# A change to a kernel

A Trainium2 kernel in raw Bass. Each change is traced through the code before it is run; then its result is given, and at the end why.

## The inputs

From the reference program:

~~~python
D_MODEL = 1024
BATCH = 1
SEQ = 512
DEPTH = 2
HEAD_DIM = 64
MIX_WIDTH = D_MODEL
ATT_Q_HEADS = (MIX_WIDTH // 2) // HEAD_DIM
ATT_KV_HEADS = 2
ATT_GROUP = ATT_Q_HEADS // ATT_KV_HEADS
ATT_WIDTH = ATT_Q_HEADS * HEAD_DIM
ATT_KV_WIDTH = ATT_KV_HEADS * HEAD_DIM
WINDOW = 128
BLOCK = 128
RWKV_HEADS = (MIX_WIDTH // 4) // HEAD_DIM
RWKV_WIDTH = RWKV_HEADS * HEAD_DIM
DECAY_LORA = 64
ICLR_LORA = 64
GATE_LORA = 128
RWKV_GN_EPS = 64e-5
CONV_WIDTH = MIX_WIDTH - ATT_WIDTH - RWKV_WIDTH
CONV_K = 3
ATT_PROJ_WIDTH = ATT_WIDTH + 2 * ATT_KV_WIDTH
RWKV_SIZES = (RWKV_WIDTH, RWKV_WIDTH, RWKV_WIDTH, DECAY_LORA, ICLR_LORA, GATE_LORA)
RWKV_PROJ_WIDTH = 3 * RWKV_WIDTH + DECAY_LORA + ICLR_LORA + GATE_LORA
CONV_PROJ_WIDTH = 3 * CONV_WIDTH
PROJ_WIDTH = ATT_PROJ_WIDTH + RWKV_PROJ_WIDTH + CONV_PROJ_WIDTH
D_FF = 2816
N_MOD = 9
EPS = 1e-6
DEPTH_2 = 1
DSA_PATTERNS = ((128, 1), (512, 4), (2048, 16))
DSA_GROUPS = 3
DSA_HEADS = 8
DSA_HEAD_DIM = 64
DSA_BLOCK = 128
def setup_inputs(seed=0):
    out = dict(first_inputs(seed))
    for name, value in second_inputs(seed + 1).items():
        if name != "x":
            out[name + "_2"] = value
    return out
def setup_inputs(seed=0):
    import zlib
    import numpy as np
    out = dict(_drawn_inputs(seed))
    spreads = {}
    factors = {'att_q_gain': 6.126,
     'att_k_gain': 6.606,
     'att_sinks': 3.67,
     'rwkv_w_w2': 8.0,
     'rwkv_a0': 3.192,
     'rwkv_a_w2': 3.246,
     'rwkv_gn_w': 3.021,
     'rwkv_gn_b': 8.0,
     'gdn_norm_w_2': 6.229,
     'w_up_a_2': 2.825}
    for name, (base, spread) in spreads.items():
        noise = np.random.default_rng([zlib.crc32(name.encode()), seed]).standard_normal(out[name].shape)
        drawn = base * np.exp(spread * noise) if base else spread * noise
        out[name] = jnp.asarray(drawn.astype(out[name].dtype))
    for name, factor in factors.items():
        out[name] = (out[name] * factor).astype(out[name].dtype)
    return out
~~~

## The kernel

This version passes the check below. Parts that the changes do not touch are left out, as marked.

~~~python
import math
from contextlib import ExitStack
import concourse.bass as bass
from concourse import mybir
F32 = mybir.dt.float32
F32R = mybir.dt.float32r
ALU = mybir.AluOpType
ACT = mybir.ActivationFunctionType
AX = mybir.AxisListType
P = 128
T = 512
D = 1024
KD = D // P
DFF = 2816
NF = DFF // P
HALF = NF // 2
DEPTH = 2
NMOD = 9
EPS = 1e-6
WIDE = 2 * KD * P
TALL = HALF * P
ADA_COLS = 256
ADA_PIECES = NMOD * D // ADA_COLS
ADA_FIRST = 2 * D // ADA_COLS
ADA_REST = 2 * ADA_PIECES - ADA_FIRST
ADA_SLOTS = {(0, 0, "up"): (0, 11), (0, 0, "down"): (11, 8), (0, 1, "up"): (19, 11), (0, 1, "down"): (30, 8),
             (1, 0, "up"): (38, 11), (1, 0, "down"): (49, 8), (1, 1, "up"): (57, 7)}
ADA_BEFORE_MIX = 38
# ... lines 29 to 50 left out
        self.low, self.up, self.more = low, up, more
# ... lines 52 to 62 left out
        self.eng, self.sem, self.n = eng, sem, 0
# ... lines 64 to 70 left out
NB = T // P
# ... lines 72 to 79 left out
SQ_ADDS = 5
# ... lines 81 to 83 left out
LAYERS = DEPTH
# ... lines 85 to 99 left out
GD_ITEMS = (("values", 0), ("values", 1), ("values", 2), ("values", 3), ("decays", 0), ("keys", 0), ("keys", 1), ("decays", 1),
            ("keys", 2), ("keys", 3), ("decays", 2), ("decays", 3))
def program(nc, w, out):
# ... lines 103 to 121 left out
    with ExitStack() as ctx:
        def sb(name, shape, dt=F32):
            return ctx.enter_context(nc.sbuf_tensor(name, shape, dt))
        def sem(name):
            return ctx.enter_context(nc.semaphore(name))
        h = sb("h", [P, KD, T])
        hn_hi = sb("hn_hi", [P, KD, T], F32R)
        hn_lo_at = -(-nc.sbuf_base // 32) * 32
        hn_lo = sb("hn_lo", [P, KD, T], F32R)
        w_raw = sb("w_raw", [P, 2, WIDE])
        w_hi_at = -(-nc.sbuf_base // 32) * 32
        w_hi = sb("w_hi", [P, 2, WIDE], F32R)
        w_lo = sb("w_lo", [P, 2, WIDE], F32R)
        arena_at = -(-nc.sbuf_base // 32) * 32
        sb("arena", [P, ARENA + 8])
        ones = sb("ones", [P, P])
        eps = sb("eps", [P, 1])
        rstd_at = -(-nc.sbuf_base // 32) * 32
        rstd = sb("rstd", [P, T])
        tmp_at = -(-nc.sbuf_base // 32) * 32
        tmp = sb("tmp", [P, 2, T])
# ... lines 143 to 146 left out
        norm_gain = sb("norm_gain", [P, KD])
        roots = sb("roots", [P, NB])
        head_roots = sb("head_roots", [P, 2, NB, 2])
        out_gain = sb("out_gain", [P, KD])
# ... lines 151 to 158 left out
        def tiles(name, first, count, shape=None, dt=F32):
# ... lines 160 to 163 left out
        act_hi = place("act_hi", [P, HALF, T], F32R)
        act_lo = place("act_lo", [P, HALF, T], F32R)
        silu = place("silu", [P, 2, T])
        act_f = place("act_f", [P, 2, T])
# ... lines 168 to 176 left out
        shift = tiles("shift", 32, 2)
# ... lines 178 to 261 left out
        ident = sb("ident", [P, P])
# ... lines 263 to 287 left out
        ps = ctx.enter_context(nc.psum_tensor("ps", [P, 8, T], F32))
        main = [[ps[:, 2 * s + t] for t in range(2)] for s in range(2)]
# ... lines 290 to 300 left out
        small = [ps[:, 4 + s] for s in range(4)]
# ... lines 302 to 403 left out
        first_done = sem("first_done")
# ... lines 405 to 424 left out
        w_lo_ready = sem("w_lo_ready")
        piece_done = sem("piece_done")
        act_evac = sem("act_evac")
        dve_evac = sem("dve_evac")
        act_f_ready = sem("act_f_ready")
        act_hi_ready = sem("act_hi_ready")
        sq_ready = sem("sq_ready")
        sq_added = sem("sq_added")
        sq_summed = sem("sq_summed")
        norm_sqrt = sem("norm_sqrt")
        norm_rooted = sem("norm_rooted")
        norm_spread = sem("norm_spread")
# ... lines 437 to 442 stand in the diff
        dve_own = sem("dve_own")
        act_own = sem("act_own")
        stored = sem("stored")
        h_final = sem("h_final")
# ... lines 447 to 541 left out
        def _(pool):
# ... lines 543 to 661 left out
            def load_ada(first, last):
                for n in range(first, last):
                    if n >= 2:
                        pool.wait_ge(ada_done, ADA_FIRST + n - 1)
                    pool.dma_start(ada_w[:, n % 2], w["ada"][ADA_FIRST + n]).then_inc(ada_loaded[n % 2], 16)
            make_masks(pool)
            pool.wait_ge(ada_done, ADA_FIRST)
# ... lines 669 to 674 left out
        def dve_ada_piece(dve, ws, piece):
            for t in range(2):
                col = 2 * piece + t
                last = dve.tensor_tensor_reduce(ws[:, t], ws[:, t], c_row[:], 1.0, b_ada[:, col:col + 1], ALU.mult, ALU.add,
                                                mod[:, col:col + 1])
            last.then_inc(ada_done, 1)
        def dve_ada_first(dve, q):
            dve.wait_ge(ada_first_loaded[q % 4], 16 * (q // 4 + 1))
            dve_ada_piece(dve, ada_first[:, q], q)
# ... lines 684 to 689 stand in the diff
            for b in range(NB):
                ins = pe.matmul(small[1][:, b:b + 1], squares[:, b * P:(b + 1) * P], ones[:, 0:1], start=(first and b == 0),
# ... lines 692 to 713 stand in the diff
            dve.tensor_tensor(rstd[:], sq[:, 0] if j == 1 else rstd[:], sq[:, j % 2], ALU.add).then_inc(sq_added, 1)
        def norm_square(act, n, j):
            if j >= 2:
                if n:
                    act.wait_ge(sq_added, SQ_ADDS * (n - 1) + max(1, j - 2))
                else:
# ... lines 720 to 725 stand in the diff
            act.wait_ge(sq_summed, KD + 2 * n)
            act.activation(roots[:], small[1][:, 0:NB], ACT.Sqrt, bias=eps[:], scale=1.0 / D).then_inc(norm_sqrt, 1)
            if not last:
                norm_act_out(act, n, shift)
        def norm_act_out(act, n, shift):
            for j in range(KD):
                act.wait_ge(hn_tmp, n * KD + j + 1)
                if shift is None:
                    act.activation(hn_hi[:, j], tmp[:, j % 2], ACT.Copy).then_inc(hn_hi_ready, 1)
# ... lines 735 to 747 stand in the diff
                dve.wait_ge(hn_hi_ready, n * KD + j + 1)
                if shift is None:
                    dve.tensor_tensor(hn_lo[:, j], tmp[:, j % 2], hn_hi[:, j].bitcast(F32), ALU.subtract).then_inc(hn_ready, 1)
# ... lines 751 to 757 stand in the diff
                dve.scalar_tensor_tensor(tmp[:, j % 2], h[:, j], norm_gain[:, j:j + 1], small[0], ALU.mult,
                                         ALU.mult).then_inc(hn_tmp, 1)
                if j:
                    low(j - 1)
            low(KD - 1)
        def split_act(act, piece, size):
            if size is None:
                return
            slot = piece[1]
            act.wait_ge(raw_loaded[slot], 8 * piece[0] + (16 if slot == 0 else 8))
            if not (isinstance(piece[0], int) and piece[0] < 2):
                act.wait_ge(piece_done, piece[0] - 1)
            act.activation(w_hi[:, slot, 0:size], w_raw[:, slot, 0:size], ACT.Copy).then_inc(w_hi_ready, 1)
        def split_dve(dve, piece, size):
            if size is None:
                return
            slot = piece[1]
# ... lines 775 to 777 left out
        def ahead(p0, n, size, i, odd):
            piece = p0 + i + 1
            slot = (p0 + odd + 1) % 2
# ... lines 781 to 783 left out
        def pe_piece(pe, p, slot, K, tiles, x_hi, x_lo, ready, by_k=False, weights=None):
# ... lines 785 to 789 left out
            def products(t, k):
                if t == 0:
                    ready(k)
                col = (k * tiles + t) * P
                wh, wl = w_his[:, col:col + P], w_los[:, col:col + P]
                bank = main[slot][t]
                pe.matmul(bank, wh, x_hi[:, k], start=(k == 0), stop=False)
                pe.matmul(bank, wh, x_lo[:, k], start=False, stop=False)
                return pe.matmul(bank, wl, x_hi[:, k], start=False, stop=(k == K - 1))
# ... lines 799 to 806 left out
            last.then_inc(piece_done, 1)
        def after_ffn(f):
            return 3 * (f // 2) + (1 if f % 2 == 0 else 3)
        def ffn_pe(pe, f):
            l = f // 2
            n = 3 * l + 2 * (f % 2)
# ... lines 813 to 818 stand in the diff
                    pe_piece(pe, p0 + i, (p0 + odd) % 2, KD, 2, hn_hi, hn_lo, ready,
                             by_k=isinstance(i, int) and i == 0 and half == 0)
                steps(pe, HALF, up)
                p1 = start_of["down", (f, half)]
                def down(i, odd):
                    def ready(k):
                        if k == 0:
                            pe.wait_ge(dve_evac, p1 - 1)
                        if k == HALF - 1:
                            pe.wait_ge(dve_evac, p1)
                    pe_piece(pe, p1 + i, (p1 + odd) % 2, HALF, 1, act_hi, act_lo, ready)
# ... lines 830 to 838 stand in the diff
            if f:
                norm_act(act, 3 * l + 2 * (f % 2), mods(l, mi))
            else:
                norm_act_out(act, 0, mods(l, mi))
            for half in range(2):
                p0 = start_of["up", (f, half)]
                a0 = (2 * f + half) * HALF
                def up(i, odd):
# ... lines 847 to 851 left out
                    act.wait_ge(piece_done, p0 + i + 1)
                    if not (p0 == 0 and isinstance(i, int) and i < 2):
                        act.wait_ge(dve_evac, p0 + i - 1)
                    act.activation(silu[:, s], main[s][0], ACT.Silu).then_inc(act_evac, 1)
                    act.wait_ge(act_f_ready, a0 + i + 1)
                    act.activation(act_hi[:, bass.ds(i, 1), :], act_f[:, s:s + 1], ACT.Copy).then_inc(act_hi_ready, 1)
                steps(act, HALF, up)
                p1 = start_of["down", (f, half)]
                def down(i, odd):
                    s = (p1 + odd) % 2
                    split_act(act, *ahead(p1, KD, TALL, i, odd))
                    if half and i == 0:
                        act.activation(warm[:], eps[:], ACT.Sqrt)
# ... lines 865 to 870 stand in the diff
                if half == 0:
                    steps(act, KD, down)
# ... lines 873 to 880 stand in the diff
            norm_dve(dve, own, 3 * l + 2 * (f % 2), gains[:, l, 2 * (f % 2)], mods(l, mi + 1), mods(l, mi), rstd_done=f == 0)
            for half in range(2):
                p0 = start_of["up", (f, half)]
                a0 = (2 * f + half) * HALF
                n0, n_ada = ADA_SLOTS.get((f, half, "up"), (0, 0))
                def up(i, odd, with_ada, p0=p0, a0=a0, n0=n0):
# ... lines 887 to 892 left out
                    dve.wait_ge(act_evac, p0 + i + 1)
                    if not (p0 == 0 and isinstance(i, int) and i < 2):
                        dve.wait_ge(dve_evac, p0 + i - 1)
                    dve.tensor_tensor(act_f[:, s], silu[:, s], main[s][1], ALU.mult).then_inc(act_f_ready, 1)
                    dve.wait_ge(act_f_ready, a0 + i + 1)
                    dve.wait_ge(act_hi_ready, a0 + i + 1)
                    dve.tensor_tensor(act_lo[:, bass.ds(i, 1), :], act_f[:, s:s + 1],
                                      act_hi[:, bass.ds(i, 1), :].bitcast(F32), ALU.subtract).then_inc(dve_evac, 1)
# ... lines 901 to 905 left out
                if half == 0:
                    if f == 0:
                        dve.wait_ge(ada_done, ADA_FIRST + n_ada)
                    own(dve.tensor_scalar(out_gain[:], mods(l, mi + 2), 1.0, 0.5, ALU.add, ALU.mult))
                p1 = start_of["down", (f, half)]
                d0, d_ada = ADA_SLOTS.get((f, half, "down"), (0, 0))
# ... lines 912 to 921 stand in the diff
                                             ALU.add).then_inc(dve_evac, 1)
                if d_ada or half:
                    for i in range(KD):
                        down(i, i % 2)
# ... lines 926 to 932 stand in the diff
                pe.wait_ge(att_masked, U)
            wide = P if n == 0 else 2 * P
# ... lines 935 to 961 left out
        def att_guests_pe(pe, l, at):
# ... lines 963 to 1010 left out
        def head_sums_pe(pe, bank, squares):
            heads = blk[:].rearrange("p (c i) -> p c i", c=2)[:, :, 0]
            for j in range(2):
                for n in range(NB):
                    col = 8 * j + 2 * n
# ... lines 1016 to 1023 left out
        def lora_pe(pe, l, step):
# ... lines 1025 to 1037 left out
            elif step == 2:
                pe.wait_ge(gates_ready, 4 * l + 1)
# ... lines 1040 to 1078 stand in the diff
            return narrow_pieces.index(p)
        def project_pe(pe, kind, at, n, first_wait=None, tiles=2, by_k=False):
            p0 = start_of[kind, at]
            def piece(i, odd):
                def ready(k):
                    if isinstance(i, int) and i == 0 and first_wait:
                        first_wait(k)
# ... lines 1086 to 1095 left out
        def project_act(act, kind, at, n, size, dest, group=None):
# ... lines 1097 to 1103 left out
        def project_dve(dve, kind, at, n, size, dest, group=None):
# ... lines 1105 to 1153 left out
        def dsa_guests_pe(pe, f, at):
            if f:
                if 2 <= at < 10:
                    dsa_pv_pe(pe, f - 1, at - 2)
                if 1 <= at < 9:
                    dsa_turn_pe(pe, f - 1, at - 1)
                if at < 8:
                    dsa_scores_pe(pe, f - 1, at)
                if at == 0:
                    dsa_v_pe(pe, f - 1, 11)
            if f < 3 and at >= 9:
                dsa_v_pe(pe, f, at - 1)
# ... lines 1166 to 1213 left out
        def first_evac_act(act, p, dest, group=None, func=ACT.Copy):
            act.wait_ge(first_done, narrow_at(p) + 1)
            act.activation(unshuffle(dest, group), in_order(ps[:, 0], group), func).then_inc(act_evac, 1)
        def second_evac_dve(dve, p, dest, group=None):
# ... lines 1218 to 1275 left out
        def gd_item_dve(dve, own, it):
# ... lines 1277 to 1279 left out
            if kind == "decays":
                tok = slice(n * P, (n + 1) * P)
                src = ps[:, bank].rearrange("p (j t) -> p j t", t=P)
# ... lines 1283 to 1285 left out
            else:
                dest, which = (gd_vt, 0) if kind == "values" else (gd_kt, 1)
# ... lines 1288 to 1301 left out
        def merge_bank(p0, i, odd, t):
            first = p0 == start_of["merge", 0] and isinstance(i, int) and i == 0
            return main[(p0 + odd) % 2][1 - t if first else t]
        def merge_gate(pe, p0, i, odd, ks):
            slot = (p0 + odd) % 2
            bank = merge_bank(p0, i, odd, 0)
            for k in ks:
                wh, wl = w_hi[:, slot, k * P:(k + 1) * P], w_lo[:, slot, k * P:(k + 1) * P]
                pe.matmul(bank, wh, hn_hi[:, k], start=(k == 0), stop=False)
# ... lines 1311 to 1323 stand in the diff
            for which in range(2):
                for group in range(3):
                    for n in range(NB):
                        last = pe.matmul(ps[0:8, 2 + 3 * which + group, n * P:(n + 1) * P], ds_stat[:, group, which, n], ident[:],
# ... lines 1328 to 1346 left out
            def merge(i, odd, p0, y_hi, y_lo, y_ready=None):
                p, slot = p0 + i, (p0 + odd) % 2
# ... lines 1349 to 1351 left out
                first = p0 == start_of["merge", 0] and isinstance(i, int) and i == 0
# ... lines 1353 to 1362 left out
            def y_sums():
# ... lines 1364 to 1366 left out
                for j in range(4):
                    pe.matmul(ps[:, 4 + j], blk[:], gd_kq[:, 0, j], start=True, stop=False, skip_group_check=True)
                    for hp in range(2):
                        last = pe.matmul(ps[half(hp), 4 + j], sel_head[64:72, 2 * j + hp], gd_rows[64:72, 0], start=False, stop=True,
                                         skip_group_check=True)
# ... lines 1372 to 1378 left out
            nn = 3 * LAYERS + 1
            for i in range(3):
                pe_piece(pe, p0 + i, (p0 + i) % 2, KD, 2, mg_hi, mg_lo, lambda k: None if i else pe.wait_ge(merged, k + 1), by_k=i == 0)
            p, slot = p0 + 3, (p0 + 3) % 2
            pe.wait_ge(w_lo_ready, p + 1)
            pe.wait_ge(act_evac, p - 1)
            pe.wait_ge(dve_evac, p - 1)
            for t in range(2):
                for k in range(KD):
                    col = (2 * k + t) * P
                    wh, wl = w_hi[:, slot, col:col + P], w_lo[:, slot, col:col + P]
# ... lines 1390 to 1393 left out
                    if t and k == KD - 3:
                        pe.wait_ge(sq_added, SQ_ADDS * nn)
                        token_sums(pe, rstd[:], True, False)
                        norm_sum(pe, nn, KD - 2)
                last.then_inc(piece_done if t else first_done, 1)
            norm_sum(pe, nn, KD - 1)
# ... lines 1400 to 1406 stand in the diff
                for at in range(12):
                    i = at // 2
# ... lines 1409 to 1563 left out
        def second_dve(dve, own):
# ... lines 1565 to 1569 left out
                    second_evac_dve(dve, start_of["dsa_in", f] + i, dsa_tile(f, 2 * i + 1), f)
# ... lines 1571 to 1693 left out
            def piece(i, odd):
# ... lines 1695 to 1700 left out
                dve.wait_ge(act_evac, p0 + i + 1)
                for t in range(2):
                    hj = h[:, 2 * i + t]
                    if t and i == 3:
                        last.then_inc(dve_evac, 1)
                        dve.wait_ge(piece_done, p0 + 4)
                    last = dve.tensor_tensor(hj, hj, tmp[:, s] if t == 0 else main[s][1], ALU.add)
                last.then_inc(dve_evac, 1)
# ... lines 1709 to 1715 stand in the diff
            if DILATION[group] == 1:
                return row
# ... lines 1718 to 1721 left out
            return ap.rearrange("p (a r i) -> p a r i", a=1, r=DILATION[group])
        def mix_pe(pe, l):
# ... lines 1724 to 1731 stand in the diff
            pe.wait_ge(rw_tokens_a, 3 * l + 1)
            pe.wait_ge(factors_ready, 5 * l + 1)
# ... lines 1734 to 1739 left out
            def turn(which):
                if which == 0:
                    pe.wait_ge(act_evac, p0 + MIX_TILES // 2)
# ... lines 1743 to 1746 left out
                src = rw_ed if which else rw_a
# ... lines 1748 to 1763 left out
            def out_products(i, ks, ts=(0, 1)):
                slot = (p1 + i) % 2
                for t in ts:
                    bank = out_bank(p1, i, t)
                    for k in ks:
                        col = (2 * k + t) * P
                        wh, wl = w_hi[:, slot, col:col + P], w_lo[:, slot, col:col + P]
# ... lines 1771 to 1796 left out
            pe.wait_ge(w_lo_ready, p1 + 2)
            out_products(1, OTHERS)
            pe.wait_ge(mixed_ready, v)
            for i in range(2):
                out_products(i, RECURRENT).then_inc(piece_done, 1)
# ... lines 1802 to 1810 stand in the diff
            if d.more:
                pe.wait_ge(delta_w1_ready, G)
            for a in range(2):
                n, j0 = d.block(s, a)
                if ready:
                    ready(a)
                def low(hp, j, c):
                    tok = slice(n * P + HD * c, n * P + HD * c + HD)
                    at = 256 * j
                    return pe.matmul(ps[half(c), level_bank(2 * a + hp), at:at + HD], d.low[0][half(hp), j0 + j, tok],
                                     d.low[1][half(hp), j0 + j, tok], start=True, stop=True)
                def up(hp, j, c):
# ... lines 1823 to 2253 left out
        def gd_delta_dve(dve, own):
# ... lines 2255 to 2273 left out
            for i in range(2):
                rhs_dve(dve, own, d, NB - 1, i)
# ... lines 2276 to 2282 stand in the diff
            def exps(u):
                U, pair = 8 * l + u, u % 2
                wide = P if u < 2 else 2 * P
                act.wait_ge(att_max, U + 1)
                for i in range(4):
                    g, j = i // 2, 2 * pair + i % 2
                    act.activation(att_s[:, pair, i, 0:wide], att_s[:, pair, i, 0:wide], ACT.Exp, bias=att_nm[:, pair, i:i + 1],
                                   scale=att_rq[:, u // 2, j, g:g + 1], accum_out=att_den[:, pair, i:i + 1])
                act.activation(att_es[:, pair], att_dd[:, pair], ACT.Exp).then_inc(att_exp, 1)
            def turned(u):
# ... lines 2293 to 2296 left out
                act.activation(att_p[:, 0:nk], ps[:, 4:4 + nk], ACT.Copy).then_inc(att_p_ready, 1)
# ... lines 2298 to 2378 left out
            act.activation(rw_r[:], rw_y[:], ACT.Square).then_inc(gn_squared, 1)
            act.wait_ge(gn_square_sums, v)
            act.activation(head_roots[:].rearrange("p j n h -> p (j n h)"), ps[:, 2, 0:4 * NB], ACT.Sqrt, bias=gn_eps[:],
                           scale=1.0 / HD).then_inc(gn_roots, 1)
            act.wait_ge(rw_out, v)
            act.activation(hn_hi[:, 4:6], rw_y[:], ACT.Copy).then_inc(rw_out_hi, 1)
            def out_piece(i, odd):
                s = (p1 + odd) % 2
                if i == 0:
                    act.wait_ge(raw_loaded[p1 % 2], 8 * (p1 + 2) + (16 if p1 % 2 == 0 else 8))
                    act.wait_ge(delta_o_ready, NB * v)
                    act.activation(out3_hi[:], w_raw[:, p1 % 2], ACT.Copy).then_inc(w_hi_ready, 1)
                elif i > 1:
                    split_act(act, *ahead(p1, KD // 2, WIDE, i, odd))
                if i:
# ... lines 2394 to 2399 stand in the diff
                else:
                    act.wait_ge(dve_evac, p1 + i - 1)
# ... lines 2402 to 2413 stand in the diff
                dve.wait_ge(vec_loaded, 32)
                dve.wait_ge(masks_ready, 1)
            own(dve.tensor_tensor(qk_gain[:], vcol(l, "q_gain"), vcol(l, "k_gain"), ALU.mult))
            own(dve.tensor_scalar(k_a_rest[:], vec[:, l, VEC_AT["k_a"]:VEC_AT["k_a"] + 2], -1.0, 1.0, ALU.mult, ALU.add))
            def masked(u):
# ... lines 2419 to 2425 left out
                dve.scalar_tensor_tensor(s, scores, HD ** -0.5, band[:, 2 * P - wide:].unsqueeze(1).broadcast_to([P, 4, wide]),
                                         ALU.mult, ALU.add).then_inc(att_masked, 1)
# ... lines 2428 to 2534 left out
            dve.tensor_tensor(hn_lo[:, 4:6], rw_y[:], hn_hi[:, 4:6].bitcast(F32), ALU.subtract).then_inc(mixed_ready, 1)
            def out_piece(i, odd):
                s = (p1 + odd) % 2
                if i == 0:
                    dve.wait_ge(w_hi_ready, p1 + 3)
                    dve.tensor_tensor(out3_lo[:], w_raw[:, p1 % 2], out3_hi[:].bitcast(F32), ALU.subtract).then_inc(w_lo_ready, 1)
                elif i != 1:
                    split_dve(dve, *ahead(p1, KD // 2, WIDE, i, odd))
                if i > 1:
# ... lines 2544 to 2549 stand in the diff
                    src = tmp[:, s] if t == 0 else out_bank(p1, i, 1)
                    last = dve.scalar_tensor_tensor(hj, src, out_gain[:, bass.ds(2 * i + t, 1)], hj, ALU.mult, ALU.add)
# ... lines 2552 to 2567 left out
        def _(act):
            act.wait_ge(c_row_loaded, 16)
            act.activation(c_row[:], c_row[:], ACT.Silu).then_inc(c_row_ready, 1)
            act.wait_ge(x_loaded, 16)
            act.wait_ge(const_ready, 2)
# ... lines 2573 to 2582 stand in the diff
        def _(dve):
            own = Chain(dve, dve_own)
            dve.wait_ge(small_loaded, 32)
            dve.wait_ge(c_row_ready, 1)
            for q in range(ADA_FIRST):
                if q == ADA_FIRST - 3:
# ... lines 2589 to 2592 left out
            dve.wait_ge(ada_done, ADA_FIRST)
# ... lines 2594 to 2614 left out
    col = lambda v, n: v.reshape(DEPTH, n, P).transpose(2, 0, 1)
# ... lines 2616 to 2629 left out
    col = lambda v, n: v.reshape(n, P).T
# ... lines 2631 to 2640 left out
    both = np.stack([np.cos(ang), sign * np.sin(ang)], 1).astype(f32)
# ... lines 2642 to 2710 left out
~~~

## The check

Each version is built for the chip and then run in the instruction-level simulator with its race detector on. The run must end, and the outputs must be finite and agree with the reference within bounds. A version can fail by a data race, a semaphore race, a deadlock, NaN or inf, wrong values, a read of memory that it has not written, or a refusal by the build. The simulator fills memory that was never written with NaN and refuses most reads of bytes that still belong to an earlier tile.

## Change 1, to the kernel above

~~~diff
--- before.py
+++ after.py
@@ -437,6 +437,9 @@
         hn_tmp = sem("hn_tmp")
         hn_hi_ready = sem("hn_hi_ready")
         hn_ready = sem("hn_ready")
+        tail_done = sem("tail_done")
+        tail_act = sem("tail_act")
+        tail_dve = sem("tail_dve")
         ada_first_loaded = [sem(f"ada_first_loaded{q}") for q in range(4)]
         ada_loaded = [sem("ada_loaded0"), sem("ada_loaded1")]
         ada_done = sem("ada_done")
@@ -684,6 +687,197 @@
         def dve_ada(dve, n):
             dve.wait_ge(ada_loaded[n % 2], 16 * (n // 2 + 1))
             dve_ada_piece(dve, ada_w[:, n % 2], ADA_FIRST + n)
+        def halved(n):
+            return 1 <= n <= 3 * LAYERS
+        def tail_of(n):
+            if n % 3 == 2:
+                return "mix", start_of["mix_out", (n // 3, 0)] + KD // 2 - 1
+            return "ffn", start_of["down", (2 * (n // 3) + (0 if n % 3 else -1), 1)] + KD - 1
+        def tails_before(n):
+            return sum(3 if m % 3 == 2 else 1 for m in range(1, n))
+        def squares_before(n):
+            return sum((KD + 2 if m % 3 == 2 else KD + 1) if m else KD for m in range(n))
+        def hn_before(n, hf=0):
+            return (KD + 2 * KD * (n - 1) if n else 0) + KD * hf
+        def norm_count(n, hf=0):
+            return 2 * n + hf if n else 1
+        def cols(hf):
+            return slice(hf * T // 2, (hf + 1) * T // 2)
+        def blocks(hf):
+            return range(hf * NB // 2, (hf + 1) * NB // 2)
+        def tail_sums_pe(pe, n, hf):
+            tiles_ = (KD - 2, KD - 1) if tail_of(n)[0] == "mix" else (KD - 1,)
+            pe.wait_ge(sq_ready, squares_before(n) + (KD if hf == 0 else KD + len(tiles_)))
+            for j in tiles_:
+                for b in blocks(hf):
+                    last = pe.matmul(small[1 + 2 * hf][:, b:b + 1], norm_squares(n)[:, j % 2, b * P:(b + 1) * P], ones[:, 0:1],
+                                     start=False, stop=True, skip_group_check=True)
+            last.then_inc(sq_summed, 1)
+        def early_sums_pe(pe, n, squares, first):
+            for hf in range(2):
+                for b in blocks(hf):
+                    pe.matmul(small[1 + 2 * hf][:, b:b + 1], squares[:, b * P:(b + 1) * P], ones[:, 0:1],
+                              start=first and b == blocks(hf)[0], stop=False, skip_group_check=True)
+        def tail_spread_pe(pe, n, hf):
+            pe.wait_ge(norm_rooted, norm_count(n, hf))
+            for b in blocks(hf):
+                last = pe.transpose(small[2 * hf][:, b * P:(b + 1) * P], roots[:, b:b + 1].broadcast_to([P, P]), ident[:])
+            last.then_inc(norm_spread, 1)
+        def split_products(pe, out_, wh, wl, x_hi, x_lo, first, stop):
+            pe.matmul(out_, wh, x_hi, start=first, stop=False)
+            pe.matmul(out_, wh, x_lo, start=False, stop=False)
+            return pe.matmul(out_, wl, x_hi, start=False, stop=stop)
+        def tail_ffn_pe(pe, n):
+            p = tail_of(n)[1]
+            slot = p % 2
+            pe.wait_ge(w_lo_ready, p + 1)
+            pe.wait_ge(act_evac, p - 1)
+            pe.wait_ge(dve_evac, p - 1)
+            for hf in range(2):
+                for k in range(HALF):
+                    wh, wl = w_hi[:, slot, k * P:(k + 1) * P], w_lo[:, slot, k * P:(k + 1) * P]
+                    last = split_products(pe, main[slot][hf][:, cols(hf)], wh, wl, act_hi[:, k, cols(hf)], act_lo[:, k, cols(hf)],
+                                          k == 0, k == HALF - 1)
+                    if hf == 0 and k == 5:
+                        pe.wait_ge(sq_added, SQ_ADDS * n)
+                        early_sums_pe(pe, n, rstd[:], True)
+                    if hf and k == 2:
+                        tail_sums_pe(pe, n, 0)
+                    if hf and k == 5:
+                        tail_spread_pe(pe, n, 0)
+                if hf == 0:
+                    last.then_inc(tail_done, 1)
+                    pe.wait_ge(sq_ready, squares_before(n) + KD - 1)
+                    early_sums_pe(pe, n, norm_squares(n)[:, (KD - 2) % 2], False)
+            last.then_inc(piece_done, 1)
+        def tail_mix_pe(pe, n):
+            p = tail_of(n)[1]
+            slot = p % 2
+            pe.wait_ge(w_lo_ready, p + 1)
+            pe.wait_ge(act_evac, p - 1)
+            pe.wait_ge(dve_evac, p - 1)
+            for hf in range(2):
+                for t in range(2):
+                    if hf:
+                        pe.wait_ge(tail_dve if t else tail_act, n)
+                    for k in range(KD):
+                        col = (2 * k + t) * P
+                        last = split_products(pe, main[slot][t][:, cols(hf)], w_hi[:, slot, col:col + P], w_lo[:, slot, col:col + P],
+                                              hn_hi[:, k, cols(hf)], hn_lo[:, k, cols(hf)], k == 0, k == KD - 1)
+                        if hf and t == 0 and k == 2:
+                            tail_sums_pe(pe, n, 0)
+                        if hf and t == 0 and k == 5:
+                            tail_spread_pe(pe, n, 0)
+                    last.then_inc(piece_done if hf and t else tail_done, 1)
+                if hf == 0:
+                    pe.wait_ge(sq_added, SQ_ADDS * n)
+                    early_sums_pe(pe, n, rstd[:], True)
+        def first_halves_pe(pe, n, p, narrow):
+            slot = p % 2
+            pe.wait_ge(w_lo_ready, p + 1)
+            pe.wait_ge(act_evac, p - 1)
+            pe.wait_ge(dve_evac, p - 1)
+            for hf in range(2):
+                for k in range(KD):
+                    pe.wait_ge(hn_ready, hn_before(n, hf) + k + 1)
+                    for t in range(2):
+                        col = (2 * k + t) * P
+                        last = split_products(pe, ps[:, t, cols(hf)] if narrow else main[slot][t][:, cols(hf)],
+                                              w_hi[:, slot, col:col + P], w_lo[:, slot, col:col + P], hn_hi[:, k, cols(hf)],
+                                              hn_lo[:, k, cols(hf)], k == 0, k == KD - 1)
+                        if hf and k == KD - 1 and (t or narrow):
+                            last.then_inc(piece_done if t else first_done, 1)
+                    if hf == 0 and k == 2:
+                        tail_sums_pe(pe, n, 1)
+                    if hf == 0 and k == 5:
+                        tail_spread_pe(pe, n, 1)
+        def tail_evac_act(act, n, hf):
+            kind, p = tail_of(n)
+            s = p % 2
+            dest, src = (tmp, main[s][0]) if kind == "mix" else (act_f, main[s][hf])
+            if hf == 0:
+                act.wait_ge(tail_done, tails_before(n) + 1)
+                act.wait_ge(dve_evac, p - 1)
+            elif kind == "mix":
+                act.wait_ge(tail_done, tails_before(n) + 3)
+            else:
+                act.wait_ge(piece_done, p + 1)
+            act.activation(dest[:, s, cols(hf)], src[:, cols(hf)], ACT.Copy).then_inc(act_evac if hf else tail_act, 1)
+        def tail_square_act(act, n, hf):
+            kind, p = tail_of(n)
+            if hf:
+                act.wait_ge(dve_evac, p + 1)
+            else:
+                act.wait_ge(tail_dve, n)
+                act.wait_ge(sq_added, SQ_ADDS * n)
+            for j in (KD - 2, KD - 1) if kind == "mix" else (KD - 1,):
+                act.activation(norm_squares(n)[:, j % 2, cols(hf)], h[:, j, cols(hf)], ACT.Square).then_inc(sq_ready, 1)
+        def tail_root_act(act, n, hf):
+            act.wait_ge(sq_summed, KD + 2 * n - 1 + hf)
+            act.activation(roots[:, hf * NB // 2:(hf + 1) * NB // 2], small[1 + 2 * hf][:, hf * NB // 2:(hf + 1) * NB // 2], ACT.Sqrt,
+                           bias=eps[:], scale=1.0 / D).then_inc(norm_sqrt, 1)
+        def norm_halves_act(act, n, shift):
+            def high(hf, j):
+                act.wait_ge(hn_tmp, hn_before(n, hf) + j + 1)
+                if shift is None:
+                    act.activation(hn_hi[:, j, cols(hf)], tmp[:, j % 2, cols(hf)], ACT.Copy).then_inc(hn_hi_ready, 1)
+                else:
+                    act.activation(hn_hi[:, j, cols(hf)], tmp[:, j % 2, cols(hf)], ACT.Identity,
+                                   bias=shift[:, j:j + 1]).then_inc(hn_hi_ready, 1)
+            tail_root_act(act, n, 0)
+            high(0, 0)
+            tail_evac_act(act, n, 1)
+            high(0, 1)
+            tail_square_act(act, n, 1)
+            high(0, 2)
+            high(0, 3)
+            tail_root_act(act, n, 1)
+            for j in range(4, KD):
+                high(0, j)
+            for j in range(KD):
+                high(1, j)
+        def tail_update_dve(dve, n, hf):
+            kind, p = tail_of(n)
+            s, c = p % 2, cols(hf)
+            dve.wait_ge(act_evac if hf else tail_act, p + 1 if hf else n)
+            if kind == "mix":
+                dve.scalar_tensor_tensor(h[:, KD - 2, c], tmp[:, s, c], out_gain[:, KD - 2:KD - 1], h[:, KD - 2, c], ALU.mult, ALU.add)
+                dve.wait_ge(piece_done if hf else tail_done, p + 1 if hf else tails_before(n) + 2)
+                src = main[s][1][:, c]
+            else:
+                src = act_f[:, s, c]
+            dve.scalar_tensor_tensor(h[:, KD - 1, c], src, out_gain[:, KD - 1:KD], h[:, KD - 1, c], ALU.mult,
+                                     ALU.add).then_inc(dve_evac if hf else tail_dve, 1)
+        def tail_rstd_dve(dve, n, hf):
+            r = roots[:, hf * NB // 2:(hf + 1) * NB // 2]
+            dve.wait_ge(norm_sqrt, norm_count(n, hf))
+            dve.reciprocal(r, r).then_inc(norm_rooted, 1)
+        def norm_halves_dve(dve, n, shift):
+            def scaled(hf, j):
+                if j >= 2:
+                    dve.wait_ge(hn_ready, hn_before(n, hf) + j - 1)
+                dve.scalar_tensor_tensor(tmp[:, j % 2, cols(hf)], h[:, j, cols(hf)], norm_gain[:, j:j + 1], small[2 * hf][:, cols(hf)],
+                                         ALU.mult, ALU.mult).then_inc(hn_tmp, 1)
+            def low(hf, j):
+                dve.wait_ge(hn_hi_ready, hn_before(n, hf) + j + 1)
+                hi = hn_hi[:, j, cols(hf)].bitcast(F32)
+                if shift is None:
+                    dve.tensor_tensor(hn_lo[:, j, cols(hf)], tmp[:, j % 2, cols(hf)], hi, ALU.subtract).then_inc(hn_ready, 1)
+                else:
+                    dve.scalar_tensor_tensor(hn_lo[:, j, cols(hf)], tmp[:, j % 2, cols(hf)], shift[:, j:j + 1], hi,
+                                             ALU.add, ALU.subtract).then_inc(hn_ready, 1)
+            tail_rstd_dve(dve, n, 0)
+            for hf in range(2):
+                dve.wait_ge(norm_spread, norm_count(n, hf))
+                scaled(hf, 0)
+                for j in range(1, KD):
+                    scaled(hf, j)
+                    low(hf, j - 1)
+                    if hf == 0 and j == 1:
+                        tail_update_dve(dve, n, 1)
+                    if hf == 0 and j == 4:
+                        tail_rstd_dve(dve, n, 1)
+                low(hf, KD - 1)
         def norm_squares(n):
             return silu if n else tmp
         def token_sums(pe, squares, first, last):
@@ -692,22 +886,16 @@
                                 stop=last, skip_group_check=True)
             return ins
         def norm_sum(pe, n, j):
-            pe.wait_ge(sq_ready, n * KD + j + 1)
+            pe.wait_ge(sq_ready, squares_before(n) + j + 1)
             token_sums(pe, norm_squares(n)[:, j % 2], j == 0, j == KD - 1).then_inc(sq_summed, 1)
-        def norm_sums(pe, n):
-            pe.wait_ge(sq_added, SQ_ADDS * n)
-            token_sums(pe, rstd[:], True, False)
-            for j in (KD - 2, KD - 1):
-                norm_sum(pe, n, j)
-            norm_spread_pe(pe, n)
         def norm_spread_pe(pe, n):
-            pe.wait_ge(norm_rooted, n + 1)
+            pe.wait_ge(norm_rooted, norm_count(n))
             for b in range(NB):
                 ins = pe.transpose(small[0][:, b * P:(b + 1) * P], roots[:, b:b + 1].broadcast_to([P, P]), ident[:])
             ins.then_inc(norm_spread, 1)
         def norm_add(dve, n, j):
             at = SQ_ADDS * (n - 1)
-            dve.wait_ge(sq_ready, n * KD + j + 1)
+            dve.wait_ge(sq_ready, squares_before(n) + j + 1)
             sq = norm_squares(n)
             if j > 1:
                 dve.wait_ge(sq_added, at + j - 1)
@@ -720,6 +908,9 @@
                     act.wait_ge(sq_summed, j - 1)
             act.activation(norm_squares(n)[:, j % 2], h[:, j], ACT.Square).then_inc(sq_ready, 1)
         def norm_act(act, n, shift, last=False):
+            if halved(n):
+                norm_halves_act(act, n, shift)
+                return
             if n == 0:
                 for j in range(KD):
                     norm_square(act, 0, j)
@@ -735,13 +926,16 @@
                 else:
                     act.activation(hn_hi[:, j], tmp[:, j % 2], ACT.Identity, bias=shift[:, j:j + 1]).then_inc(hn_hi_ready, 1)
         def norm_dve_rstd(dve, own, n):
-            dve.wait_ge(norm_sqrt, n + 1)
+            dve.wait_ge(norm_sqrt, norm_count(n))
             dve.reciprocal(roots[:], roots[:]).then_inc(norm_rooted, 1)
         def norm_dve(dve, own, n, gain, scale, shift, rstd_done=False):
             if scale is None:
                 own(dve.tensor_copy(norm_gain[:], gain))
             else:
                 own(dve.scalar_tensor_tensor(norm_gain[:], scale, 1.0, gain, ALU.add, ALU.mult))
+            if halved(n):
+                norm_halves_dve(dve, n, shift)
+                return
             if not rstd_done:
                 norm_dve_rstd(dve, own, n)
             def low(j):
@@ -751,7 +945,7 @@
                 else:
                     dve.scalar_tensor_tensor(hn_lo[:, j], tmp[:, j % 2], shift[:, j:j + 1], hn_hi[:, j].bitcast(F32),
                                              ALU.add, ALU.subtract).then_inc(hn_ready, 1)
-            dve.wait_ge(norm_spread, n + 1)
+            dve.wait_ge(norm_spread, norm_count(n))
             for j in range(KD):
                 if j >= 2:
                     dve.wait_ge(hn_ready, n * KD + j - 1)
@@ -813,6 +1007,9 @@
             for half in range(2):
                 p0 = start_of["up", (f, half)]
                 def up(i, odd):
+                    if halved(n) and half == 0 and isinstance(i, int) and i == 0:
+                        first_halves_pe(pe, n, p0, False)
+                        return
                     def ready(k):
                         if isinstance(i, int) and i == 0 and half == 0:
                             pe.wait_ge(hn_ready, n * KD + k + 1)
@@ -830,9 +1027,9 @@
                 if half == 0:
                     steps(pe, KD, down)
                 else:
-                    for i in range(KD):
+                    for i in range(KD - 1):
                         down(i, i % 2)
-                    norm_sums(pe, after_ffn(f))
+                    tail_ffn_pe(pe, after_ffn(f))
         def ffn_act(act, f):
             l = f // 2
             mi = 0 if f % 2 == 0 else 6
@@ -865,6 +1062,10 @@
                     if half and i:
                         act.wait_ge(dve_evac, p1 + i)
                         norm_square(act, after_ffn(f), i - 1)
+                    if half and i == KD - 1:
+                        tail_evac_act(act, after_ffn(f), 0)
+                        tail_square_act(act, after_ffn(f), 0)
+                        return
                     act.wait_ge(piece_done, p1 + i + 1)
                     act.wait_ge(dve_evac, p1 + i - 1)
                     act.activation(act_f[:, s], main[s][0], ACT.Copy).then_inc(act_evac, 1)
@@ -873,8 +1074,6 @@
                 else:
                     for i in range(KD):
                         down(i, i % 2)
-                    act.wait_ge(dve_evac, p1 + KD)
-                    norm_square(act, after_ffn(f), KD - 1)
         def ffn_dve(dve, own, f):
             l = f // 2
             mi = 0 if f % 2 == 0 else 6
@@ -912,10 +1111,13 @@
                 def down(i, odd):
                     s = (p1 + odd) % 2
                     split_dve(dve, *ahead(p1, KD, TALL, i, odd))
-                    if d_ada:
+                    if d_ada and not (half and i == KD - 1):
                         dve_ada(dve, d0 + i)
                     if half and 2 <= i < SQ_ADDS + 2:
                         norm_add(dve, after_ffn(f), i - 1)
+                    if half and i == KD - 1:
+                        tail_update_dve(dve, after_ffn(f), 0)
+                        return
                     dve.wait_ge(act_evac, p1 + i + 1)
                     hj = h[:, bass.ds(i, 1), :]
                     dve.scalar_tensor_tensor(hj, act_f[:, s:s + 1], out_gain[:, bass.ds(i, 1)], hj, ALU.mult,
@@ -926,7 +1128,7 @@
                 else:
                     steps(dve, KD, down)
             if f < 2:
-                dve.wait_ge(ada_done, ADA_FIRST + (ADA_BEFORE_MIX if f == 0 else ADA_REST))
+                dve.wait_ge(ada_done, ADA_FIRST + (ADA_BEFORE_MIX - 1 if f == 0 else ADA_REST))
         def att_scores_pe(pe, l, u):
             n, pair, U = u // 2, u % 2, 8 * l + u
             if U:
@@ -1040,39 +1242,21 @@
                 for j in range(2):
                     last = pe.matmul(ps[:, 2 + j], lora[:, 1, j * P:(j + 1) * P], proj[:, 13], start=True, stop=True)
                 last.then_inc(lora_out, 1)
-        def narrow_pe(pe, p, ready=None, tiles=2, by_k=False, guests=None):
+        def narrow_pe(pe, p, tiles=2, guests=None):
             slot = p % 2
             pe.wait_ge(w_lo_ready, p + 1)
-            def free(t):
+            for t in range(tiles):
                 if t == 0:
                     pe.wait_ge(act_evac, p)
                 else:
                     pe.wait_ge(dve_evac, p)
-            def products(t, k):
-                col = (k * tiles + t) * P
-                wh, wl = w_hi[:, slot, col:col + P], w_lo[:, slot, col:col + P]
-                pe.matmul(ps[:, t], wh, hn_hi[:, k], start=(k == 0), stop=False)
-                pe.matmul(ps[:, t], wh, hn_lo[:, k], start=False, stop=False)
-                last = pe.matmul(ps[:, t], wl, hn_hi[:, k], start=False, stop=(k == KD - 1))
-                if k == KD - 1:
-                    last.then_inc(first_done if t < tiles - 1 else piece_done, 1)
-            if by_k:
-                for t in range(tiles):
-                    free(t)
                 for k in range(KD):
-                    if ready:
-                        ready(k)
-                    for t in range(tiles):
-                        products(t, k)
-                for t in range(tiles):
+                    col = (k * tiles + t) * P
+                    last = split_products(pe, ps[:, t], w_hi[:, slot, col:col + P], w_lo[:, slot, col:col + P], hn_hi[:, k], hn_lo[:, k],
+                                          k == 0, k == KD - 1)
+                last.then_inc(first_done if t < tiles - 1 else piece_done, 1)
+                if guests:
                     guests(t)
-            else:
-                for t in range(tiles):
-                    free(t)
-                    for k in range(KD):
-                        products(t, k)
-                    if guests:
-                        guests(t)
         narrow_pieces = [s + i for p, s in zip(phases, starts) if p[0] in ("mix_in", "dsa_in", "gdn_in", "dsa_z", "gdn_z")
                          for i in range(p[2])]
         def narrow_at(p):
@@ -1311,13 +1495,15 @@
                 pe.matmul(bank, wh, hn_lo[:, k], start=False, stop=False)
                 pe.matmul(bank, wl, hn_hi[:, k], start=False, stop=(k == KD - 1))
         def second_pe(pe):
-            nn = 3 * LAYERS * KD
             for f in range(4):
                 p0 = start_of["dsa_in", f] if f < 3 else start_of["gdn_in", 0]
                 for i in range(6):
-                    first = f == 0 and i == 0
-                    narrow_pe(pe, p0 + i, (lambda k: pe.wait_ge(hn_ready, nn + k + 1)) if first else None, by_k=first,
-                              guests=lambda t: dsa_guests_pe(pe, f, 2 * i + t))
+                    if f == 0 and i == 0:
+                        first_halves_pe(pe, 3 * LAYERS, p0, True)
+                        for t in range(2):
+                            dsa_guests_pe(pe, f, t)
+                    else:
+                        narrow_pe(pe, p0 + i, guests=lambda t: dsa_guests_pe(pe, f, 2 * i + t))
             narrow_pe(pe, start_of["gdn_ba", 0], tiles=1)
             pe.wait_ge(att_out, A0 + 24)
             pe.wait_ge(att_exp, A0 + 24)
@@ -1400,7 +1586,6 @@
             norm_spread_pe(pe, nn)
         def second_act(act):
             act.wait_ge(vec2_loaded, 16)
-            act.wait_ge(dve_evac, start_of["dsa_in", 0])
             norm_act(act, 3 * LAYERS, None)
             for f in range(4):
                 p0 = start_of["dsa_in", f] if f < 3 else start_of["gdn_in", 0]
@@ -1709,7 +1894,7 @@
             for i in range(4):
                 piece(i, i % 2)
             norm_dve_rstd(dve, own, 3 * LAYERS + 1)
-            dve.wait_ge(norm_spread, 3 * LAYERS + 2)
+            dve.wait_ge(norm_spread, norm_count(3 * LAYERS + 1))
             for j in range(KD):
                 dve.scalar_tensor_tensor(mg[:, j], h[:, j], v2("final", j), small[0], ALU.mult, ALU.mult).then_inc(h_final, 1)
         def rows_order(row, group):
@@ -1724,8 +1909,12 @@
             v = l + 1
             p0 = start_of["mix_in", (l, 0)]
             for i in range(MIX_TILES // 2):
-                narrow_pe(pe, p0 + i, (lambda k: pe.wait_ge(hn_ready, (3 * l + 1) * KD + k + 1)) if i == 0 else None, by_k=i == 0,
-                          guests=lambda t: att_guests_pe(pe, l, 2 * i + t))
+                if i == 0:
+                    first_halves_pe(pe, 3 * l + 1, p0, True)
+                    for t in range(2):
+                        att_guests_pe(pe, l, t)
+                else:
+                    narrow_pe(pe, p0 + i, guests=lambda t: att_guests_pe(pe, l, 2 * i + t))
             pe.wait_ge(att_out, 8 * v)
             pe.wait_ge(kk_norms, 2 * v)
             pe.wait_ge(gates_ready, 4 * v)
@@ -1802,9 +1991,9 @@
             def out_piece(i, odd):
                 pe_piece(pe, p1 + i, (p1 + odd) % 2, KD, 2, hn_hi, hn_lo, lambda k: None,
                          weights=(out3_hi[:], out3_lo[:]) if i == 2 else None)
-            for i in range(2, KD // 2):
+            for i in range(2, KD // 2 - 1):
                 out_piece(i, i % 2)
-            norm_sums(pe, 3 * l + 2)
+            tail_mix_pe(pe, 3 * l + 2)
         def mats_pe(pe, d, s, ready=None):
             G = d.group + s
             pe.wait_ge(delta_xy_ready, 4 * LEVELS * G)
@@ -2276,7 +2465,6 @@
                 state_dve(dve, d, NB - 1, i)
         def mix_act(act, l):
             v = l + 1
-            act.wait_ge(dve_evac, start_of["mix_in", (l, 0)])
             norm_act(act, 3 * l + 1, mods(l, 3))
             p0 = start_of["mix_in", (l, 0)]
             p_end = p0 + MIX_TILES // 2
@@ -2394,6 +2582,10 @@
                     act.wait_ge(dve_evac, p1 + i)
                     norm_square(act, 3 * l + 2, 2 * i - 2)
                     norm_square(act, 3 * l + 2, 2 * i - 1)
+                if i == KD // 2 - 1:
+                    tail_evac_act(act, 3 * l + 2, 0)
+                    tail_square_act(act, 3 * l + 2, 0)
+                    return
                 act.wait_ge(piece_done, p1 + i + 1)
                 if isinstance(i, int) and i < 2:
                     act.wait_ge(mixed_ready, v)
@@ -2402,12 +2594,11 @@
                 act.activation(tmp[:, s], out_bank(p1, i, 0), ACT.Copy).then_inc(act_evac, 1)
             for i in range(KD // 2):
                 out_piece(i, i % 2)
-            act.wait_ge(dve_evac, p1 + KD // 2)
-            norm_square(act, 3 * l + 2, KD - 2)
-            norm_square(act, 3 * l + 2, KD - 1)
         def mix_dve(dve, own, l):
             v = l + 1
             norm_dve(dve, own, 3 * l + 1, gains[:, l, 1], mods(l, 4), mods(l, 3))
+            if l == 0:
+                dve_ada(dve, ADA_BEFORE_MIX - 1)
             own(dve.tensor_scalar(out_gain[:], mods(l, 5), 1.0, None, ALU.add))
             p0 = start_of["mix_in", (l, 0)]
             if l == 0:
@@ -2544,6 +2735,9 @@
                     norm_add(dve, 3 * l + 2, 2 * i - 2)
                 if i:
                     norm_add(dve, 3 * l + 2, 2 * i - 1)
+                if i == KD // 2 - 1:
+                    tail_update_dve(dve, 3 * l + 2, 0)
+                    return
                 dve.wait_ge(act_evac, p1 + i + 1)
                 for t in range(2):
                     hj = h[:, bass.ds(2 * i + t, 1), :].rearrange("p a t -> p (a t)")
@@ -2573,10 +2767,8 @@
             norm_act(act, 0, None, last=True)
             split_act(act, (0, 0), WIDE)
             for l in range(LAYERS):
-                act.wait_ge(dve_evac, start_of["up", (2 * l, 0)])
                 ffn_act(act, 2 * l)
                 mix_act(act, l)
-                act.wait_ge(dve_evac, start_of["up", (2 * l + 1, 0)])
                 ffn_act(act, 2 * l + 1)
             second_act(act)
         @block.vector
~~~

### Trace

1. Hunks in diff order.
 - Semaphores `tail_done`, `tail_act`, `tail_dve` are added.
 - Helpers cut norms 1 to 6 and the piece before each into column halves. They touch `main`, `small[0..3]` (banks 4 to 7), `roots`, `tmp`, `act_f`, `silu`, `h`, `hn_hi`, `hn_lo`.
 - `norm_sum`, `norm_add`, rstd and spread waits take new counts; `norm_sums` is gone.
 - `norm_act` and `norm_dve` branch on `halved(n)`.
 - FFN: first up piece becomes `first_halves_pe`, last down piece `tail_ffn_pe`, with ACT and DVE tails. Ada item 37 moves, and the wait drops to `ADA_BEFORE_MIX - 1`.
 - `narrow_pe` loses `ready` and `by_k`.
 - Mix and second stage use `first_halves_pe`; mix_out ends in `tail_mix_pe`.
 - Four `act.wait_ge(dve_evac, start_of[...])` sites go.

2. Piece numbers. An FFN has 2*(11+8)=38 pieces. The projection is 768+1024+768=2560 columns, 20 tiles, 10 pieces, and mix_out has 4. The starts are mix_in 38, mix_out 48, up 52, layer 1 at 90, mix_in 128, mix_out 138, up 142, dsa_in 180. Tails are pieces 37, 51, 89, 127, 141, 179: all odd, slot 1, banks 2 and 3. This assumes the hidden phase list has only these phases.

3. Does `first_halves_pe` overwrite a bank still being evacuated? It waits `act_evac, p - 1`, where narrow pieces waited for `p`. `low(0, 0)` can release PE before ACT performs `tail_evac_act(act, n, 1)`. PE then writes `ps[:, 0]` and `ps[:, 1]` (or `main[0]`), while ACT reads `main[1][..]`, bank 2 or 3. With an even start these differ. Piece p-2 used slot 0, and the p-1 counts cover it. The weaker wait is enough.

4. Bank use in the tails. FFN: half 0 is in bank 2, half 1 in bank 3; ACT reads 2 while PE writes 3. Mix: both halves share a bank per t, and `pe.wait_ge(tail_dve if t else tail_act, n)` holds half 1 until the half-0 reader finishes. The second `start=True` clears only bits, as the Trainium skill's PSUM page states, and half 0 is finished data. Sums sit in 5 and 7, spreads in 4 and 6. While ACT reads 5, PE is in 3 or 2. While DVE reads 4, PE sums in 7 and spreads in 6. No pair meets in one bank.

5. Accumulation bits. `early_sums_pe` gives `start` to b=0 in bank 5 and b=2 in bank 7. b=1 and b=3 find clear bits and overwrite, and later sums add. Columns match: ACT reads bank 5 columns 0:2 and bank 7 columns 2:4. FFN tiles summed: rstd holds 0 to 5, tile 6 comes early, tile 7 in the tail. Mix: rstd, then tiles 6 and 7 in the tail. Each is counted once.

6. `sq_ready`. Norm 0 gives 8. FFN gives 7 full plus 1+1, which is 9; mix gives 6 plus 2+2, which is 10. `squares_before` agrees. The half-0 wait at KD is 7+1 or 6+2, and the half-1 wait is 9 or 10. `sq_summed` is 8 then two per norm: n=1 waits 9 and 10; norm 7 waits 22 = 8+12+2. `norm_sqrt`, `norm_rooted` and `norm_spread` are 1, then 2,3 up to 12,13, and norm 7 is 14 = `norm_count(7)`.

7. `tail_done`. FFN posts 1, mix 3. At n=2 the prior total is 1; ACT waits 2, DVE 3, ACT half 1 waits 4. For n=3 the prior total is 4. `tail_act` and `tail_dve` rise once per norm. `act_evac`, `dve_evac` and `piece_done` still rise once per tail piece, on half 1. `first_done` comes from the narrow first piece at t=0, k=7 of half 1.

8. Can the interleave deadlock? PE spread 0 needs DVE rstd 0, ACT root 0, PE `tail_sums` 0, ACT square, and DVE update 0. Each precedes it, and PE sums at k=2 before the spread at k=5. Next, PE at half-0 k=2 needs `low(0, 2)`. DVE runs update 1 after `low(0, 0)`, and ACT does `tail_evac` 1 after `high(0, 0)` and square 1 after `high(0, 1)`. `tail_sums` 1 follows. ACT root 1 comes after `high(0, 3)`, which needs only `scaled(0, 3)`. DVE rstd 1 follows `low(0, 3)`. PE k=5 needs `low(0, 5)`, after rstd 1, then spreads. No cycle among printed lines.

9. One engine's own hazards, since the code waits on its own semaphores. `scaled(hf, j)` for j>=2 waits for `low(hf, j-2)`, at `hn_before + j - 1`. n=1 half 0: base 8, j=2 waits 9. Half 1: base 16. For j=0,1 the half's columns differ from the other half's. In mix, `tmp[:, 1, cols(0)]` is read by update 0, and DVE later waits `norm_sqrt`, whose chain includes `tail_dve`. `tmp[:, 1, cols(1)]` is read by update 1, and `scaled(1, 1)` follows the half-1 spread, whose chain includes `dve_evac` p+1. The same chains cover `h[:, 6]` and `h[:, 7]`.

10. Does ACT overwrite `hn_hi` while `tail_mix_pe` still reads it? Half 1 reads `cols(1)`. `high(0, j)` writes `cols(0)` after spread 0, which PE issues after half 0. `high(1, j)` follows spread 1, issued after the tail piece. The `hn_lo` writes keep the same order. This also replaces the removed `dve_evac` waits: ACT writes `hn_hi` only after `hn_tmp`, and reads updated `h` only after `tail_dve` or `dve_evac, p + 1`.

11. Squares slots. Tile 7 takes slot 1, last used by tile 5. `act.wait_ge(sq_added, SQ_ADDS * n)` covers it, and in the mix tail tile 6 over tile 4 likewise. PE's reads precede the next `piece_done` or `first_done`, so later `silu` or arena writes come after.

12. Ada item 37. It is piece 45, columns 90 and 91: layer 1, modulation 2. Mix 0 needs modulations 3 to 5 of layer 0, so waiting for 8+37 is enough. `ada_w` slot 1 stays live until norm 1 ends. A load of item 39 waits for 46, supplied in `mix_dve`. Placement of `ada_w` and pool order are left out, so an alias with an early mix buffer cannot be settled.

13. `second_act` waits `vec2_loaded` before the root that PE now needs inside piece 179. The issuer of that load is left out; no printed line makes it depend on that piece. Removed `ready`/`by_k` arguments have no printed caller left.

14. Operands. ACT and DVE access PSUM in fp32, PE writes within one bank at 256 columns, and no Pool operand is added. Slices `hf * NB // 2` give 0:2 and 2:4.

15. Weighing. No printed line yields a fault. The riskiest access is the narrow first piece writing banks 0 and 1 on a p-1 wait, closed by every tail having slot 1. The remaining risk is the unseen place of `ada_w` and the unseen vec2 load. The forecast is a pass.

Verdict before the run: it passes the check (chance of passing: 77 in 100).

### Result

The version passed the check. It also gave the right result on a Trainium2 chip.

## Why change 1 passed

A near version failed with a data race:

~~~text
PsumBankConflict: PSUM bank conflict (core 0): PE WRITE(ps) and the earlier DVE READ(ps) both use PSUM bank 4, partitions 0-31, and nothing orders them: the earlier instruction is DVE instruction #1972 and engine PE is only synchronized with DVE instructions through #1964.
[cut]
~~~

From that version to this one:

~~~diff
--- before.py
+++ after.py
@@ -1895,5 +1895,5 @@
                 piece(i, i % 2)
             norm_dve_rstd(dve, own, 3 * LAYERS + 1)
-            dve.wait_ge(norm_spread, 3 * LAYERS + 2)
+            dve.wait_ge(norm_spread, norm_count(3 * LAYERS + 1))
             for j in range(KD):
                 dve.scalar_tensor_tensor(mg[:, j], h[:, j], v2("final", j), small[0], ALU.mult, ALU.mult).then_inc(h_final, 1)
~~~

The change makes norms 1 to 6 post `norm_spread` twice each, so every absolute wait on it had to be recounted. Norm 0 posts 1 and norms 1 to 6 post 12, so 13 stand before the final norm, number 7. Its own spread brings 14, and `norm_count(3 * LAYERS + 1)` is 14.

The near version kept `dve.wait_ge(norm_spread, 3 * LAYERS + 2)`, which is 8 and already met. DVE then read `small[0]`, which is bank 4, straight after its reciprocal. PE released its transposes into the same bank on `norm_rooted`. Nothing ordered the two, which is what the message reports: PE WRITE(ps) against the earlier DVE READ(ps) in bank 4. DVE #1972 is likely one of the `h_final` reads, and #1964 likely the reciprocal; the message does not name the lines.

The deciding rule comes from the code's own counts: a wait must be at least the running total including the increment it needs. The PSUM page adds that TensorE writing and VectorE reading one bank and quadrant together is a hardware error. Before the change each norm posted once, so 8 was exact. The halves are kept apart similarly: sums in banks 5 and 7, spreads in 4 and 6, and `pe.wait_ge(tail_dve if t else tail_act, n)` before the mix tail rewrites a bank.

The trace in hindsight. The forecast was right. Step 6 decided it: it recounted `norm_sqrt`, `norm_rooted` and `norm_spread` to 13 after norm 6 and 14 for norm 7, the exact value the near version missed, though it did not say what a left-over 8 would do. Steps 4 and 8 closed the bank and deadlock risks. Step 2 assumed the hidden phase list, and steps 12 and 13 left open where `ada_w` lies and who issues the `vec2_loaded` load. The pass settles both doubts for the checked run: no race on `ada_w` and no deadlock were reported.

To carry over. When a change makes some stages post a shared semaphore more often, recount every absolute wait on it, above all in later stages whose own code is otherwise unchanged: a threshold left too low is met early and orders nothing after the increment it needs.
